# A change to a kernel

A Trainium2 kernel in Tile for eight cores. Each change is traced through the code before it is run; then its result is given, and at the end why.

## The inputs

From the reference program:

~~~python
D_MODEL = 1024
BATCH = 1
SEQ = 2048
DEPTH = 1
PLE_DIM = 256
RWKV_HEAD_DIM = 64
RWKV_WIDTH = D_MODEL // 2
RWKV_HEADS = RWKV_WIDTH // RWKV_HEAD_DIM
DECAY_LORA = 64
AAA_LORA = 64
GATE_LORA = 128
POOL_WINDOWS = (2, 4, 8, 16)
POOL_GROUPS = len(POOL_WINDOWS)
POOL_WIDTH = D_MODEL // 2
POOL_GROUP_DIM = POOL_WIDTH // POOL_GROUPS
N_BRANCHES = 2
D_FF = 4 * D_MODEL
RMS_EPS = 1e-6
GN_EPS = 64e-5
L2_EPS = 1e-12
RWKV_COLS = 3 * RWKV_WIDTH + DECAY_LORA + AAA_LORA + GATE_LORA
GATE_COLS = N_BRANCHES * D_MODEL
D_IN = RWKV_COLS + POOL_WIDTH + GATE_COLS
kernel_name = "hybrid_rwkv7_multipool_gated"
_first_inputs = setup_float32
~~~

## The kernel

This version passes the check below. Parts that the changes do not touch are left out, as marked.

~~~python
import math
from concourse import mybir
import concourse.bass as bass
import concourse.replica_groups as rg
F32 = mybir.dt.float32
BF = mybir.dt.bfloat16
H16 = mybir.dt.float16
U16 = mybir.dt.uint16
I32 = mybir.dt.int32
ALU = mybir.AluOpType
ACT = mybir.ActivationFunctionType
MUL, ADD, SUB, MAX = ALU.mult, ALU.add, ALU.subtract, ALU.max
T = 256
HALO = 16
D = 1024
NW = 11
CDEC = 0.5 * math.exp(-0.5)
def input_shard_spec():
    return {"p": (None, None, ("core_a", "core_b", "hbm"), None)}
def kernel(tc, ins, outs):
    nc = tc.nc
    out = outs[0]
    V, S, G_, PE = nc.vector, nc.scalar, nc.gpsimd, nc.tensor
# ... lines 24 to 26 left out
    with es:
# ... lines 28 to 30 left out
        cp = es.enter_context(tc.tile_pool(name="cp", bufs=1))
        def mmps(shape, dt=F32, tag="mm", bufs=3):
            return ps.tile(shape, dt, name="ps_" + tag, tag=tag, bufs=bufs)
        def scps(shape, dt=F32):
            return mmps(shape, dt, tag="sc", bufs=5)
        def chunk(ap2d, k0, nk, c0, ncol):
            t = wp.tile([128, nk, ncol], BF, name="w", tag="w")
            src = ap2d[k0 * 128:(k0 + nk) * 128, c0:c0 + ncol].rearrange("(k p) c -> p k c", p=128)
            nc.sync.dma_start(out=t[:], in_=src)
            return t
        x2d = ins["x"][0]
        x_own = cp.tile([128, 2, D], BF, name="x_own")
        x_halo = cp.tile([HALO, D], BF, name="x_halo")
        AQ, GQ = nc.scalar, nc.gpsimd
        tabl = cp.tile([128, 2], F32, name="tabl")
        V.memset(tabl[:], 0.0)
        S.activation(out=tabl[:, 0:1], in_=tabl[:, 1:2], func=ACT.Exp)
        mg_ = cp.tile([128, 8, T], BF, name="merged")
        warm = mg_[:, 0:2, :].rearrange("p a t -> p (a t)")
# ... lines 50 to 56 stand in the diff
        trf = cp.tile([128, 129], F32, name="trf")
        V.memset(trf[:], 1.0)
        G_.affine_select(out=idf[:], in_=idf[:], pattern=[[-1, 128]], compare_op=ALU.is_equal, fill=0.0, base=0, channel_multiplier=1)
        wps = mmps([128, 512])
        for q in range(14):
            PE.matmul(wps[:], lhsT=warm[:, 0:128], rhs=warm, start=True, stop=True)
# ... lines 63 to 79 stand in the diff
        wl = cp.tile([128, 512], BF, name="wl")
        wd = cp.tile([128, 512], BF, name="wd")
        wg = cp.tile([128, 512], BF, name="wg")
        V.memset(wd[64:128, :], 0.0)
        def param_rows(gi_, grp):
            prow = cp.tile([48, 128], BF, name=f"prow{gi_}")
            V.memset(prow[:], 0.0)
            off = 0
            for name, n, q in grp:
                src = ins[name][0]
                if name == "r_k":
                    src = src.rearrange("h n -> (h n)")
                q.dma_start(out=prow[off:off + n, :], in_=src.rearrange("(j p) -> j p", p=128))
                rows[name] = off + 48 * gi_
# ... lines 94 to 105 stand in the diff
        V.tensor_copy(ident[:], idf[:])
        id16 = cp.tile([128, 128], H16, name="id16")
        V.tensor_copy(id16[:], idf[:])
        cmat = cp.tile([128, 128], BF, name="cmat")
        bones = cp.tile([128, 128], BF, name="bones")
        V.memset(bones[:], 0.0)
        V.memset(bones[0:64, 0:64], 1.0)
        V.memset(bones[64:128, 64:128], 1.0)
        V.scalar_tensor_tensor(out=cmat[:], in0=bones[:], scalar=-1.0 / 64, in1=ident[:], op0=MUL, op1=ADD)
        bsel = cp.tile([128, 2], BF, name="bsel")
# ... lines 116 to 122 left out
        def rsqrt(v, pool, nm):
            shp = list(v.shape)
            y = pool.tile(shp, F32, name="rsy_" + nm, tag="rsy_" + nm, bufs=2)
            hv = pool.tile(shp, F32, name="rsh_" + nm, tag="rsh_" + nm, bufs=2)
            t = pool.tile(shp, F32, name="rst_" + nm, tag="rst_" + nm, bufs=2)
            V.tensor_scalar(out=y[:].bitcast(I32), in0=v.bitcast(I32), scalar1=-0.5, scalar2=1597463007.0, op0=MUL, op1=ADD)
            V.tensor_scalar(out=hv[:], in0=v, scalar1=-0.5, scalar2=None, op0=MUL)
            for it in range(2):
                V.tensor_tensor(out=t[:], in0=y[:], in1=hv[:], op=MUL)
                V.tensor_tensor(out=t[:], in0=t[:], in1=y[:], op=MUL)
                V.scalar_tensor_tensor(out=(v if it == 1 else y[:]), in0=t[:], scalar=1.5, in1=y[:], op0=ADD, op1=MUL)
# ... lines 134 to 141 stand in the diff
            PE.transpose(pp_[:], prows[gi_][:], ident[0:48, 0:48])
            V.tensor_copy(pvs[gi_][:], pp_[:])
        def parn(name, j, n):
            o = rows[name]
            return pvs[o // 48][:, o % 48 + j:o % 48 + j + n]
        def par(name, j):
            return parn(name, j, 1)
        def derived(name, n, s1, s2=None):
            t = cp.tile([128, n], F32, name="dv_" + name)
            if s2 is None:
                V.tensor_scalar(out=t[:], in0=parn(name, 0, n), scalar1=s1, scalar2=None, op0=MUL)
            else:
# ... lines 154 to 165 stand in the diff
        fp = es3.enter_context(tc.tile_pool(name="fp", bufs=1))
        thg = fp.tile([128, 16, T], H16, name="thg")
        m2 = fp.tile([128, 8, T], BF, name="m2")
        hT = fp.tile([128, 8, HALO + T], H16, name="hT")
        otT = fp.tile([128, 4, T], BF, name="otT")
        es2 = contextlib.ExitStack()
        es2.__enter__()
        bp = es2.enter_context(tc.tile_pool(name="poolb", bufs=1))
        rp = es2.enter_context(tc.tile_pool(name="rp", bufs=1))
        vv = rp.tile([128, 4, T], H16, name="vv")
# ... lines 176 to 182 stand in the diff
        rz = rp.tile([128, 4, T], H16, name="rz")
        k2 = rp.tile([128, 4, T], H16, name="k2")
        EI = rp.tile([128, 8, 128], F32, name="EI")
        xg = rp.tile([128, T], H16, name="xg")
        XR = rp.tile([128, 8, 768], H16, name="XR")
        TT = rp.tile([128, 16, 128], H16, name="TT")
        VT = rp.tile([128, 8, 2, 64], H16, name="VT")
        WU = rp.tile([128, 16, 128], H16, name="WU")
        BD = rp.tile([128, 2, 4, 128], H16, name="BD")
        BDT = rp.tile([128, 2, 4, 128], H16, name="BDT")
        PSI = rp.tile([128, 2, 4, 64], H16, name="PSI")
        XP = rp.tile([128, 4, 192], H16, name="XP")
        with tc.tile_pool(name="prepa", bufs=1) as pp:
            h = pp.tile([128, 2, D], H16, name="h")
            hh = pp.tile([HALO, D], H16, name="hh")
            junk = pp.tile([128, D], BF, name="junk")
            ss = pp.tile([128, 3], F32, name="ss")
            V.memset(ss[:], 1.0)
            junk2 = pp.tile([128, D], BF, name="junk2")
            S.activation(out=junk[:], in_=x_own[:, 0, :], func=ACT.Square, accum_out=ss[:, 0:1])
            V.scalar_tensor_tensor(out=junk2[:], in0=x_own[:, 1, :], scalar=1.0, in1=x_own[:, 1, :], op0=MUL, op1=MUL, accum_out=ss[:, 1:2])
            S.activation(out=junk[0:HALO, :], in_=x_halo[:], func=ACT.Square, accum_out=ss[0:HALO, 2:3])
            for c0, c1 in ((0, 2), (2, 3)):
                V.tensor_scalar(out=ss[:, c0:c1], in0=ss[:, c0:c1], scalar1=1.0 / D, scalar2=1e-6, op0=MUL, op1=ADD)
                G_.tensor_tensor(out=ss[:, c0:c1], in0=ss[:, c0:c1], in1=nh3[:, c0:c1], op=ALU.pow)
            hs = pp.tile([HALO, 1], F32, name="hs")
# ... lines 209 to 215 stand in the diff
                    PE.transpose(tp[:, HALO + i * 128:HALO + (i + 1) * 128], h[:, i, k * 128:(k + 1) * 128], id16[:])
                PE.transpose(tp[:, 0:HALO], hh[:, k * 128:(k + 1) * 128], id16[0:HALO, 0:HALO])
                if k % 2 == 0:
                    S.activation(out=hT[:, k, :], in_=tp[:], func=ACT.Copy, scale=par("g_mix", k))
                else:
                    V.tensor_scalar(out=hT[:, k, :], in0=tp[:], scalar1=par("g_mix", k), scalar2=None, op0=MUL)
        def zmm(w, half, n0, n):
            z = mmps([128, n])
            for k in range(8):
                PE.matmul(z[:], lhsT=w[:, k, half * 128:(half + 1) * 128], rhs=hT[:, k, n0:n0 + n], start=(k == 0), stop=(k == 7))
            return z
        def shifted(w, half, ct, dst):
            z = zmm(w, half, HALO - 1, T + 1)
# ... lines 229 to 269 stand in the diff
            shifted(w_lora, 0, 12, lw[:])
            S.activation(out=lwd[0:64, :], in_=lw[0:64, :], func=ACT.Tanh)
            dth = pp.tile([128, 2, 512], H16, name="dth")
            for c in range(2):
# ... lines 274 to 322 stand in the diff
        ctab = cp.tile([128, 8, 4, 16], F32, name="ctab")
        for gi, win in enumerate((2, 4, 8, 16)):
            V.memset(ctab[:, :, gi, :], 1.0 / win)
            V.tensor_scalar(out=ctab[:, 0, gi, :], in0=cnt[:], scalar1=1.0 / win, scalar2=None, op0=MAX)
        param_rows(1, (("b_gates", 16, GQ), ("pool_scale", 4, GQ), ("ln_x_w", 4, GQ), ("ln_x_b", 4, GQ), ("g_mlp", 8, GQ), ("g_ple", 8, GQ)))
# ... lines 328 to 379 stand in the diff
                return t[:, us, :].rearrange("p u (m x) -> p u m x", x=2 * b)
            def step1(li, hf):
                b = LEV[li]
                nb = 64 // b
                P1 = P1F[li]
                p1 = scps([128, 8, nb, b])
                for g in range(2):
                    us = slice(hf * 8 + g * 4, hf * 8 + g * 4 + 4)
                    for i in range(4):
                        u = hf * 8 + g * 4 + i
                        PE.matmul(p1[:, g * 4 + i, :, :], lhsT=GM[:, u, 0, :], rhs=lr(TM[:, u, :], b)[:, :, 0:b], start=True, stop=True)
                    V.copy_predicated(lr4(P1, us, b)[:, :, :, 0:b], mlev[:, 2 + li, :].rearrange("p (m i) -> p m i", i=b).unsqueeze(1).to_broadcast([128, 4, nb, b]), p1[:, g * 4:g * 4 + 4])
            def step2(li, g4):
# ... lines 393 to 395 left out
                us = slice(g4 * 4, g4 * 4 + 4)
                t2 = scps([128, 2, 4, nb, b])
                for i in range(4):
                    u = g4 * 4 + i
                    if li < 5:
                        PE.matmul(t2[:, 0, i, :, :], lhsT=TT[:, u, :], rhs=lr(P1[:, u, :], b)[:, :, 0:b], start=True, stop=True)
                    PE.matmul(t2[:, 1, i, :, :], lhsT=P1[:, u, :], rhs=lr(TT[:, u, :], b)[:, :, b:2 * b], start=True, stop=True)
                if li < 5:
                    if g4 % 2 == 0:
                        V.tensor_copy(lr4(TM, us, b)[:, :, :, 0:b], t2[:, 0])
                    else:
                        S.activation(out=lr4(TM, us, b)[:, :, :, 0:b], in_=t2[:, 0], func=ACT.Copy)
                S.activation(out=lr4(TT, us, b)[:, :, :, b:2 * b], in_=t2[:, 1], func=ACT.Copy)
            step1(0, 0)
# ... lines 410 to 416 stand in the diff
                    if li < 5:
                        step1(li + 1, hf)
            for g4 in range(4):
# ... lines 420 to 429 stand in the diff
                    cj = c * 4 + j
# ... lines 431 to 440 stand in the diff
                    V.tensor_tensor(out=BD[hs_, c, :, hs_], in0=f[hs_, :, 0:64], in1=el[hs_].to_broadcast([64, 4, 64]), op=MUL)
                V.tensor_tensor(out=PSI[:, c, :, :], in0=f[:, :, 64:128], in1=el.to_broadcast([128, 4, 64]), op=MUL)
                bt = scps([128, 4, 128], H16)
                for j in range(4):
                    PE.transpose(bt[:, j, :], BD[:, c, j, :], id16[:])
                S.activation(out=BDT[:, c, :, :], in_=bt[:], func=ACT.Copy)
            ft = scps([128, 4, 128])
            for j in range(4):
                PE.matmul(ft[:, j, :], lhsT=BD[:, 0, j, :], rhs=BDT[:, 1, j, :], start=True, stop=True)
# ... lines 450 to 454 left out
        with tc.tile_pool(name="post", bufs=1, reuse_waits="tile") as qp:
            with tc.collective(replica_groups=[list(range(8))], shared_outs=[XR[:]], sems=1) as cc:
                (recv,) = cc.sems
                inc = cc.remote_dma_broadcast_einops(XR[:], XP[:].rearrange("p j f -> p (j f)"), remote_sem=recv, repeat="R p f -> S p R f")
                cc.wait_inc(recv, inc, acquire=[XR[:]])
            if True:
# ... lines 461 to 484 left out
                for ch in range(4, 8):
                    w = chunk(w_in, 0, 8, 2304 + 256 * ch, 256)
                    for i in range(2):
                        z = zmm(w, i, HALO, T)
                        S.activation(out=thg[:, 2 * ch + i, :], in_=z[:], func=ACT.Tanh, scale=0.5, bias=hbg[:, 2 * ch + i:2 * ch + i + 1])
            for hf in range(2):
                w = chunk(w_in, 0, 8, 256 * hf, 256)
                for i in range(2):
                    shifted(w, i, 2 * hf + i, rz[:, 2 * hf + i, :])
# ... lines 494 to 511 stand in the diff
                        for j in range(0, 4, 2):
                            g = scps([128, 2, 2, 128])
                            for i in range(2):
                                rhs = AR[hs_, j + i, c, 1, :]
# ... lines 516 to 522 stand in the diff
                    q = scps([128, 4, 128])
                    yl = scps([128, 4, 128])
                    for j in range(4):
                        cj = c * 4 + j
                        for h_ in range(2):
                            hs_ = slice(h_ * 64, (h_ + 1) * 64)
                            u = unit(h_, c, j)
                            PE.matmul(q[hs_, j, :], lhsT=WU[:, u, 0:64], rhs=GM[:, u, 1, :], start=True, stop=True)
                            PE.matmul(yl[hs_, j, :], lhsT=WU[:, u, 64:128], rhs=GM[:, u, 1, :], start=True, stop=False)
# ... lines 532 to 557 left out
            for h_ in range(2):
                hs_ = slice(h_ * 64, (h_ + 1) * 64)
                V.tensor_copy(BDS[hs_, 0, :, hs_], s0[hs_, :, :])
                V.tensor_tensor(out=BDS[hs_, 1, :, hs_], in0=sm[hs_, :, :], in1=PSI[hs_, 0, :, :], op=ADD)
            yt = qp.tile([128, 4, T], H16, name="yt")
            ysq = qp.tile([128, 4, T], BF, name="ysq")
            for c in range(2):
                y = scps([128, 4, 128])
                for j in range(4):
# ... lines 567 to 585 stand in the diff
                    PE.matmul(mx[:], lhsT=pwt[:, gi, :], rhs=pooled[:, gi, :], start=True, stop=True)
                    S.activation(out=mixed[:, gi, :], in_=mx[:], func=ACT.Copy, scale=par("pool_scale", gi))
                for hf in range(2):
                    w = chunk(ins["w_out_b"][0], 0, 4, 512 * hf, 512)
                    for i in range(4):
                        ct = hf * 4 + i
# ... lines 592 to 598 left out
                for k in range(2):
                    tp = mmps([128, T], BF)
# ... lines 601 to 616 left out
        m1p_cm = tc.tile_pool(name="m1p", bufs=1, reuse_waits="tile")
        m1p = m1p_cm.__enter__()
        for hf in range(2):
# ... lines 620 to 630 left out
        lp = es.enter_context(tc.tile_pool(name="lp", bufs=1, reuse_waits="tile"))
        xT = lp.tile([128, 8, T], BF, name="xT")
        for k in range(8):
            tp = scps([128, T], BF)
# ... lines 635 to 683 left out
        G_.dma_start(out=gf[:], in_=ins["g_final"][:].partition_broadcast(128))
# ... lines 685 to 693 left out
        for i in range(2):
            for n in range(2):
                for q in range(4):
                    for hl, xx in enumerate((x1h, x1l)):
                        PE.matmul(y2[i][n][:, q * 128:(q + 1) * 128], lhsT=xx[:, 4 * n + q, i * 128:(i + 1) * 128], rhs=ident[:], start=(q == 0 and hl == 0), stop=False)
        w2 = []
        def ff2(i, ci):
            n, q = ci % 2, ci // 2
            for k in range(4):
                PE.matmul(y2[i][n][:], lhsT=uT[:, 4 * q + k, i * 128:(i + 1) * 128], rhs=w2[ci][:, k, :], start=False, stop=(q == 7 and k == 3))
        wpg = lp.tile([128, 8, D], H16, name="wpg")
# ... lines 705 to 711 stand in the diff
            V.tensor_scalar(out=sp[:, 2 * w:2 * w + 1], in0=sp[:, 2 * w:2 * w + 1], scalar1=1.0 / D, scalar2=1e-6, op0=MUL, op1=ADD)
            V.scalar_tensor_tensor(out=rs[:, w:w + 1], in0=sp[:, 2 * w + 1:2 * w + 2], scalar=1.0 / D, in1=sp[:, 2 * w:2 * w + 1], op0=MUL, op1=ADD)
            G_.tensor_tensor(out=rs[:, w:w + 1], in0=rs[:, w:w + 1], in1=nhalf[:, 0:1], op=ALU.pow)
        def ple(i):
            x2 = lp.tile([128, D], F32, name="x2", tag="x2", bufs=2)
            sp = lp.tile([128, 4], F32, name="sp", tag="sp", bufs=2)
            rs = lp.tile([128, 2], F32, name="rs", tag="rs", bufs=2)
            jk = lp.tile([128, 512], BF, name="jk", tag="jk", bufs=1)
# ... lines 720 to 728 left out
            for n in range(2):
                tp = scps([128, 4, 128], H16)
# ... lines 731 to 755 left out
            else:
                for q in range(NP[i]):
                    src = x3g[:, q * w_:(q + 1) * w_]
# ... lines 759 to 792 left out
~~~

## The check

Each version is built for the chip and then run in the instruction-level simulator with its race detector on. The run must end, and the outputs must be finite and agree with the reference within bounds. A version can fail by a data race, a semaphore race, a deadlock, NaN or inf, wrong values, a read of memory that it has not written, or a refusal by the build. The simulator fills memory that was never written with NaN and refuses most reads of bytes that still belong to an earlier tile. Tile gives a tile its slot at its first write; tiles of one tag take their slots in the order in which the code first writes them, while other ready work may be reordered; a deadlock over slots is found when the kernel is built.

## Change 1, to the kernel above

~~~diff
--- before.py
+++ after.py
@@ -50,7 +50,7 @@
         V.memset(warm, 0.0)
         idf = cp.tile([128, 128], F32, name="idf")
         V.memset(idf[:], 1.0)
-        mf = cp.tile([128, 256], F32, name="mf")
+        mf = cp.tile([128, 128], F32, name="mf")
         V.memset(mf[:], 1.0)
         mlf = cp.tile([128, 8, 64], F32, name="mlf")
         V.memset(mlf[:], 1.0)
@@ -63,17 +63,6 @@
         for i in range(2):
             nc.sync.dma_start(out=x_own[:, i, :], in_=x2d[bass.ds(pid * T + i * 128, 128), :])
         nc.sync.dma_start(out=x_halo[:], in_=x2d[bass.ds((pid * T + 2048 - HALO) % 2048, HALO), :])
-        for q in range(2):
-            G_.affine_select(out=mf[:, q * 128:(q + 1) * 128], in_=mf[:, q * 128:(q + 1) * 128], pattern=[[1, 128]],
-                             compare_op=ALU.is_ge, fill=0.0, base=q - 1, channel_multiplier=-1)
-        G_.affine_select(out=trf[:], in_=trf[:], pattern=[[1, 129]], compare_op=ALU.is_ge, fill=0.0, base=-1, channel_multiplier=-1)
-        G_.affine_select(out=mlf[:, 0, :], in_=mlf[:, 0, :], pattern=[[-2, 64]], compare_op=ALU.is_equal, fill=0.0, base=-1, channel_multiplier=1)
-        G_.affine_select(out=mlf[:, 1, :], in_=mlf[:, 1, :], pattern=[[-2, 64]], compare_op=ALU.is_equal, fill=0.0, base=0, channel_multiplier=1)
-        LEV = [2, 4, 8, 16, 32, 64]
-        for li, b in enumerate(LEV):
-            m = mlf[:, 2 + li, :].rearrange("p (m i) -> p m i", i=b)
-            G_.affine_select(out=m, in_=m, pattern=[[-2 * b, 64 // b], [0, b]], compare_op=ALU.is_ge, fill=0.0, base=-b, channel_multiplier=1)
-            G_.affine_select(out=m, in_=m, pattern=[[2 * b, 64 // b], [0, b]], compare_op=ALU.is_ge, fill=0.0, base=2 * b - 1, channel_multiplier=-1)
         w_in = ins["w_in"][0]
         rows = {}
         prows = []
@@ -94,12 +83,12 @@
                 off += n
             prows.append(prow)
         param_rows(0, (("g_mix", 8, AQ), ("mu_shift", 14, AQ), ("k_k", 4, AQ), ("a0", 4, nc.sync), ("k_a", 4, nc.sync), ("r_k", 4, nc.sync)))
+        w_lora = chunk(w_in, 0, 8, 1536, 256)
         w_k = [chunk(w_in, 0, 8, 512 + 256 * hf, 256) for hf in range(2)]
-        w_lora = chunk(w_in, 0, 8, 1536, 256)
         GQ.dma_start(out=wd[0:64, :], in_=ins["w_decay_up"][0])
         GQ.dma_start(out=wd[64:65, :], in_=ins["w0"][:])
         GQ.dma_start(out=wl[64:128, :], in_=ins["w_aaa_up"][0])
-        mg = cp.tile([128, 2, 128], U16, name="mg")
+        mg = cp.tile([128, 1, 128], U16, name="mg")
         mlev = cp.tile([128, 8, 64], U16, name="mlev")
         tri = cp.tile([128, 129], H16, name="tri")
         ident = cp.tile([128, 128], BF, name="ident")
@@ -134,8 +123,6 @@
         flag = cp.tile([128, 8], F32, name="flag")
         V.memset(flag[:], 1.0)
         V.memset(flag[:, 0:1], 0.0)
-        lnh = cp.tile([128, 1], F32, name="lnh")
-        V.memset(lnh[:], math.log(0.5))
         pvs = [cp.tile([128, 48], F32, name=f"pv{q}") for q in range(2)]
         def param_cols(gi_):
             pp_ = scps([128, 48], BF)
@@ -154,12 +141,6 @@
                 V.tensor_scalar(out=t[:], in0=parn(name, 0, n), scalar1=s1, scalar2=s2, op0=MUL, op1=ADD)
             return t
         param_cols(0)
-        omm = derived("mu_shift", 14, -1.0, 1.0)
-        nha0 = derived("a0", 4, -0.5)
-        tmk = derived("k_a", 4, -1.0, 2.0)
-        hrk = derived("r_k", 4, 0.5)
-        nka = cp.tile([128, 4], F32, name="nka")
-        V.tensor_scalar(out=nka[:], in0=parn("k_a", 0, 4), scalar1=-1.0, scalar2=None, op0=MUL)
         ppt = cp.tile([128, 2, D], BF, name="ppt")
         es3 = contextlib.ExitStack()
         es3.__enter__()
@@ -176,7 +157,6 @@
         AR = rp.tile([128, 4, 2, 2, 128], BF, name="AR")
         nbt = rp.tile([128, 4, T], BF, name="nbt")
         kt = rp.tile([128, 4, T], BF, name="kt")
-        gm = rp.tile([128, 4, T], H16, name="gm")
         bv = rp.tile([128, 4, T], F32, name="bv")
         GM = rp.tile([128, 16, 4, 128], H16, name="GM")
         TM = rp.tile([128, 16, 128], H16, name="TM")
@@ -209,7 +189,12 @@
             V.tensor_tensor(out=hs[:], in0=ss[0:HALO, 2:3], in1=flag[0:HALO, bass.ds(pid, 1)], op=MUL)
             for i in range(2):
                 V.tensor_scalar(out=h[:, i, :], in0=x_own[:, i, :], scalar1=ss[:, i:i + 1], scalar2=None, op0=MUL)
-            V.tensor_scalar(out=hh[:], in0=x_halo[:], scalar1=hs[:], scalar2=None, op0=MUL)
+            S.activation(out=hh[:], in_=x_halo[:], func=ACT.Copy, scale=hs[:])
+            omm = derived("mu_shift", 14, -1.0, 1.0)
+            nha0 = derived("a0", 4, -0.5)
+            tmk = derived("k_a", 4, -0.5, 1.0)
+            nka = cp.tile([128, 4], F32, name="nka")
+            V.tensor_scalar(out=nka[:], in0=parn("k_a", 0, 4), scalar1=-0.5, scalar2=None, op0=MUL)
             for k in range(8):
                 tp = mmps([128, HALO + T], H16)
                 for i in range(2):
@@ -229,41 +214,39 @@
             tmp = rp.tile([128, T], F32, name="shtmp", tag="shtmp", bufs=3)
             S.activation(out=tmp[:], in_=z[:, 0:T], func=ACT.Copy, scale=par("mu_shift", ct))
             V.scalar_tensor_tensor(out=dst, in0=z[:, 1:T + 1], scalar=omm[:, ct:ct + 1], in1=tmp[:], op0=MUL, op1=ADD)
-        V.tensor_copy(tri[:], trf[:])
-        V.tensor_copy(mg[:].rearrange("p q t -> p (q t)"), mf[:])
-        V.tensor_copy(mlev[:], mlf[:])
+        G_.affine_select(out=mf[:], in_=mf[:], pattern=[[1, 128]], compare_op=ALU.is_ge, fill=0.0, base=-1, channel_multiplier=-1)
+        G_.affine_select(out=trf[:], in_=trf[:], pattern=[[1, 129]], compare_op=ALU.is_ge, fill=0.0, base=-1, channel_multiplier=-1)
+        G_.affine_select(out=mlf[:, 0, :], in_=mlf[:, 0, :], pattern=[[-2, 64]], compare_op=ALU.is_equal, fill=0.0, base=-1, channel_multiplier=1)
+        G_.affine_select(out=mlf[:, 1, :], in_=mlf[:, 1, :], pattern=[[-2, 64]], compare_op=ALU.is_equal, fill=0.0, base=0, channel_multiplier=1)
+        LEV = [2, 4, 8, 16, 32, 64]
+        for li, b in enumerate(LEV):
+            m = mlf[:, 2 + li, :].rearrange("p (m i) -> p m i", i=b)
+            G_.affine_select(out=m, in_=m, pattern=[[-2 * b, 64 // b], [0, b]], compare_op=ALU.is_ge, fill=0.0, base=-b, channel_multiplier=1)
+            G_.affine_select(out=m, in_=m, pattern=[[2 * b, 64 // b], [0, b]], compare_op=ALU.is_ge, fill=0.0, base=2 * b - 1, channel_multiplier=-1)
+        G_.tensor_copy(tri[:], trf[:])
+        G_.tensor_copy(mg[:, 0, :], mf[:, 0:128])
+        G_.tensor_copy(mlev[:].rearrange("p a b -> p (a b)"), mlf[:].rearrange("p a b -> p (a b)"))
         identb = id16[:].unsqueeze(1).to_broadcast([128, 16, 128])
-        for q in range(16):
-            G_.memset(GM[:, q, :, :].rearrange("p b c -> p (b c)"), 0.0)
-        G_.memset(BD[:].rearrange("p a b c -> p (a b c)"), 0.0)
+        for q in range(8):
+            G_.memset(GM[:, 2 * q:2 * q + 2, 0:4:2, :], 0.0)
         for q in range(4):
+            G_.tensor_copy(TM[:, 4 * q:4 * q + 4, :], identb[:, 4 * q:4 * q + 4, :])
             G_.tensor_copy(TT[:, 4 * q:4 * q + 4, :], identb[:, 4 * q:4 * q + 4, :])
-            G_.tensor_copy(TM[:, 4 * q:4 * q + 4, :], identb[:, 4 * q:4 * q + 4, :])
-        def compact_sums(src):
-            n2 = scps([128, 2, 8])
+        def unit(h_, c, j):
+            return (j // 2) * 8 + h_ * 4 + c * 2 + j % 2
+        def compact_sums(src, js):
+            n2 = scps([128, 2, 2 * len(js)])
             for c in range(2):
-                for j in range(4):
-                    PE.matmul(n2[:, c, 2 * j:2 * j + 2], lhsT=src[:, j, c * 128:(c + 1) * 128], rhs=bsel[:], start=True, stop=True)
+                for q, j in enumerate(js):
+                    PE.matmul(n2[:, c, 2 * q:2 * q + 2], lhsT=src[:, j, c * 128:(c + 1) * 128], rhs=bsel[:], start=True, stop=True)
             return n2
-        def expand(src_bf, j):
-            e = scps([128, T])
-            for c in range(2):
-                PE.matmul(e[:, c * 128:(c + 1) * 128], lhsT=src_bf[:, c * 8 + 2 * j:c * 8 + 2 * j + 2, :].rearrange("p a b -> p (a b)"), rhs=ident[:], start=True, stop=True)
+        def expand(src_bf, js, nj):
+            e = scps([128, 2, T])
+            for i, j in enumerate(js):
+                for c in range(2):
+                    PE.matmul(e[:, i, c * 128:(c + 1) * 128], lhsT=src_bf[:, (c * nj + j) * 2:(c * nj + j) * 2 + 2, :].rearrange("p a b -> p (a b)"), rhs=ident[:], start=True, stop=True)
             return e
         with tc.tile_pool(name="prepb", bufs=1) as pp:
-            kz = pp.tile([128, 4, T], H16, name="kz")
-            sq = pp.tile([128, 4, T], BF, name="sq", tag="tmp2k", bufs=3)
-            for hf in range(2):
-                for i in range(2):
-                    j = 2 * hf + i
-                    shifted(w_k[hf], i, 4 + j, kz[:, j, :])
-                    S.activation(out=sq[:, j, :], in_=kz[:, j, :], func=ACT.Square, scale=par("k_k", j))
-            n2 = compact_sums(sq)
-            rnf = pp.tile([128, 2, 8], F32, name="rnf")
-            rnb = pp.tile([128, 16, 64], BF, name="rnb")
-            V.tensor_scalar(out=rnf[:], in0=n2[:], scalar1=1e-24, scalar2=None, op0=MAX)
-            rn16 = rnf[:].rearrange("p a b -> p (a b)")
-            rsqrt(rn16, pp, "kk")
             lw = pp.tile([128, T], H16, name="lw")
             lwd = pp.tile([128, T], H16, name="lwd")
             V.memset(lwd[64:128, :], 1.0)
@@ -274,49 +257,58 @@
                 u = scps([128, 512])
                 PE.matmul(u[:], lhsT=lwd[:, c * 128:(c + 1) * 128], rhs=wd[:], start=True, stop=True)
                 S.activation(out=dth[:, c, :], in_=u[:], func=ACT.Tanh, scale=0.5)
-            V.tensor_scalar(out=dth[:], in0=dth[:], scalar1=1.0, scalar2=None, op0=ADD)
-            V.tensor_copy(rnb[:], rn16.unsqueeze(2).to_broadcast([128, 16, 64]))
+                V.tensor_scalar(out=dth[:, c, :], in0=dth[:, c, :], scalar1=1.0, scalar2=None, op0=ADD)
             mth = pp.tile([128, 4, T], H16, name="mth")
+            EX = pp.tile([128, 8, 128], F32, name="EX")
+            EN = pp.tile([128, 8, 128], F32, name="EN")
+            mthm = pp.tile([128, 4, T], H16, name="mthm")
+            kz = pp.tile([128, 4, T], H16, name="kz")
+            kkz = pp.tile([128, 4, T], H16, name="kkz")
+            sq = pp.tile([128, 4, T], BF, name="sq")
+            kk = pp.tile([128, 4, T], H16, name="kk")
+            b2 = pp.tile([128, 4, T], H16, name="b2")
             for jj in range(2):
                 u = scps([128, 2, T])
                 for i in range(2):
                     j = 2 * jj + i
                     PE.matmul(u[:, i, :], lhsT=wl[64:128, j * 128:(j + 1) * 128], rhs=lw[64:128, :], start=True, stop=True)
                     S.activation(out=mth[:, j, :], in_=u[:, i, :], func=ACT.Tanh, scale=-0.5, bias=nha0[:, j:j + 1])
-            EX = pp.tile([128, 8, 128], F32, name="EX")
-            EN = pp.tile([128, 8, 128], F32, name="EN")
-            for j in range(4):
-                LL = scps([128, 2, 256])
-                for c in range(2):
-                    PE.matmul(LL[:, c, 0:129], lhsT=dth[:, c, j * 128:(j + 1) * 128], rhs=tri[:], start=True, stop=True)
-                S.activation(out=EX[:, 2 * j:2 * j + 2, :], in_=LL[:, :, 0:128], func=ACT.Exp, scale=-CDEC)
-                S.activation(out=EN[:, 2 * j:2 * j + 2, :], in_=LL[:, :, 1:129], func=ACT.Exp, scale=CDEC, bias=lnh[:])
-                S.activation(out=EI[:, 2 * j:2 * j + 2, :], in_=LL[:, :, 1:129], func=ACT.Exp, scale=-CDEC)
+                for j in (2 * jj, 2 * jj + 1):
+                    LL = scps([128, 2, 256])
+                    for c in range(2):
+                        PE.matmul(LL[:, c, 0:129], lhsT=dth[:, c, j * 128:(j + 1) * 128], rhs=tri[:], start=True, stop=True)
+                    S.activation(out=EX[:, 2 * j:2 * j + 2, :], in_=LL[:, :, 0:128], func=ACT.Exp, scale=-CDEC)
+                    S.activation(out=EN[:, 2 * j:2 * j + 2, :], in_=LL[:, :, 1:129], func=ACT.Exp, scale=CDEC)
+                    S.activation(out=EI[:, 2 * j:2 * j + 2, :], in_=LL[:, :, 1:129], func=ACT.Exp, scale=-CDEC)
+                P = slice(2 * jj, 2 * jj + 2)
+                V.tensor_scalar(out=mthm[:, P, :], in0=mth[:, P, :], scalar1=0.5, scalar2=-0.5, op0=MUL, op1=ADD)
+                for j in (2 * jj, 2 * jj + 1):
+                    V.tensor_scalar(out=k2[:, j, :], in0=mth[:, j, :], scalar1=nka[:, j:j + 1], scalar2=tmk[:, j:j + 1], op0=MUL, op1=ADD)
             ELC = EI[:, :, 127].rearrange("p (j c) -> p j c", c=2)
-            kk = pp.tile([128, 4, T], H16, name="kk")
-            for j in range(4):
-                e = expand(rnb, j)
-                V.scalar_tensor_tensor(out=kk[:, j, :], in0=kz[:, j, :], scalar=par("k_k", j), in1=e[:], op0=MUL, op1=MUL)
-            mthm = pp.tile([128, 4, T], H16, name="mthm")
-            V.tensor_scalar(out=mthm[:], in0=mth[:], scalar1=-1.0, scalar2=None, op0=ADD)
-            kk8 = kk[:].rearrange("p j (c t) -> p (j c) t", c=2)
-            V.tensor_tensor(out=AR[:, :, :, 0, :].rearrange("p j c t -> p (j c) t"), in0=kk8, in1=EX[:], op=MUL)
-            b2 = pp.tile([128, 4, T], H16, name="b2", tag="tmp2k", bufs=3)
-            V.tensor_tensor(out=b2[:], in0=mthm[:], in1=kk[:], op=MUL)
-            V.tensor_tensor(out=nbt[:].rearrange("p j (c t) -> p (j c) t", c=2), in0=b2[:].rearrange("p j (c t) -> p (j c) t", c=2), in1=EN[:], op=MUL)
-            for j in range(4):
-                S.activation(out=k2[:, j, :], in_=mth[:, j, :], func=ACT.Identity, scale=nka[:, j:j + 1], bias=tmk[:, j:j + 1])
-            V.tensor_tensor(out=k2[:], in0=k2[:], in1=kz[:], op=MUL)
-            V.tensor_tensor(out=kt[:].rearrange("p j (c t) -> p (j c) t", c=2), in0=k2[:].rearrange("p j (c t) -> p (j c) t", c=2), in1=EN[:], op=MUL)
-            for hf in range(2):
-                w = chunk(w_in, 0, 8, 1024 + 256 * hf, 256)
+            def cv(t, P):
+                return t[:, P, :].rearrange("p j (c t) -> p (j c) t", c=2)
+            for jj in range(2):
+                P = slice(2 * jj, 2 * jj + 2)
+                E8 = slice(4 * jj, 4 * jj + 4)
                 for i in range(2):
-                    shifted(w, i, 8 + 2 * hf + i, vv[:, 2 * hf + i, :])
-            shifted(w_lora, 1, 13, xg[:])
-            S.activation(out=xg[:], in_=xg[:], func=ACT.Tanh, scale=0.5)
-            V.tensor_scalar(out=xg[:], in0=xg[:], scalar1=0.5, scalar2=0.5, op0=MUL, op1=ADD)
-        def unit(h_, c, j):
-            return h_ * 8 + c * 4 + j
+                    j = 2 * jj + i
+                    shifted(w_k[jj], i, 4 + j, kz[:, j, :])
+                    V.tensor_scalar(out=kkz[:, j, :], in0=kz[:, j, :], scalar1=par("k_k", j), scalar2=None, op0=MUL)
+                    V.tensor_tensor(out=sq[:, j, :], in0=kkz[:, j, :], in1=kkz[:, j, :], op=MUL)
+                n2 = compact_sums(sq, (2 * jj, 2 * jj + 1))
+                rnf = pp.tile([128, 2, 4], F32, name="rnf", tag="rnf", bufs=2)
+                rnb = pp.tile([128, 8, 64], BF, name="rnb", tag="rnb", bufs=2)
+                V.tensor_scalar(out=rnf[:], in0=n2[:], scalar1=1e-24, scalar2=None, op0=MAX)
+                rn8 = rnf[:].rearrange("p a b -> p (a b)")
+                rsqrt(rn8, pp, "kk")
+                V.tensor_copy(rnb[:], rn8.unsqueeze(2).to_broadcast([128, 8, 64]))
+                V.tensor_tensor(out=k2[:, P, :], in0=k2[:, P, :], in1=kz[:, P, :], op=MUL)
+                V.tensor_tensor(out=cv(kt, P), in0=cv(k2, P), in1=EN[:, E8, :], op=MUL)
+                e = expand(rnb, (0, 1), 2)
+                V.tensor_tensor(out=kk[:, P, :], in0=kkz[:, P, :], in1=e[:], op=MUL)
+                V.tensor_tensor(out=AR[:, P, :, 0, :].rearrange("p j c t -> p (j c) t"), in0=cv(kk, P), in1=EX[:, E8, :], op=MUL)
+                V.tensor_tensor(out=b2[:, P, :], in0=mthm[:, P, :], in1=kk[:, P, :], op=MUL)
+                V.tensor_tensor(out=cv(nbt, P), in0=cv(b2, P), in1=EN[:, E8, :], op=MUL)
         cnt = cp.tile([128, 16], F32, name="cnt")
         G_.iota(cnt[:], pattern=[[1, 16]], base=1, channel_multiplier=0, allow_small_or_imprecise_dtypes=True)
         V.reciprocal(cnt[:], cnt[:])
@@ -328,52 +320,73 @@
         GQ.dma_start(out=wg[:], in_=ins["w_gate_up"][0])
         param_cols(1)
         hbg = derived("b_gates", 16, 0.5)
-        with tc.tile_pool(name="inv", bufs=1, reuse_waits="tile") as ip:
-            def preset():
-                t = ip.tile([128, 16, 128], H16, name="P1F", tag="P1F", bufs=4)
+        if True:
+            xrf = XR[:].rearrange("p r f -> p (r f)")
+            pbuf = [xrf[:, 2048 * q:2048 * q + 2048].rearrange("p (u t) -> p u t", u=16) for q in range(3)]
+            pbuf.append(mg_[:].rearrange("p a t -> p (a t)").bitcast(H16).rearrange("p (u t) -> p u t", u=16))
+            TK = [ppt[:].rearrange("p a t -> p (a t)")[:, 1024 * q:1024 * q + 1024].rearrange("p (u t) -> p u t", u=8) for q in range(2)]
+            TK.append(otT[:].rearrange("p a t -> p (a t)").rearrange("p (u t) -> p u t", u=8))
+            X2 = m2[:, 0:4, :].rearrange("p a t -> p (a t)").bitcast(H16).rearrange("p (u t) -> p u t", u=8)
+            def preset(li):
+                t = pbuf[li % 4]
                 for q in range(4):
                     G_.tensor_copy(t[:, 4 * q:4 * q + 4, :], identb[:, 4 * q:4 * q + 4, :])
                 return t
-            P1F = [preset() for _ in range(3)]
-            TK = ip.tile([128, 8, 3, 128], BF, name="TK")
-            X2 = ip.tile([128, 8, 128], H16, name="X2")
-            for h_ in range(2):
-                hs_ = slice(h_ * 64, (h_ + 1) * 64)
+            P1F = [preset(q) for q in range(3)]
+            def gram(jp):
+                us = slice(8 * jp, 8 * jp + 8)
                 tA = scps([128, 8, 64])
-                for c in range(2):
-                    for j in range(4):
-                        PE.matmul(tA[:, c * 4 + j, :], lhsT=AR[hs_, j, c, 0, :], rhs=nbt[hs_, j, c * 128:(c + 1) * 128:2], start=True, stop=True)
-                V.copy_predicated(TM[:, h_ * 8:h_ * 8 + 8, 0::2], mlev[:, 0, :].unsqueeze(1).to_broadcast([128, 8, 64]), tA[:])
                 tB = scps([128, 8, 64])
-                for c in range(2):
-                    for j in range(4):
-                        PE.matmul(tB[:, c * 4 + j, :], lhsT=nbt[hs_, j, c * 128:(c + 1) * 128], rhs=AR[hs_, j, c, 0, 1::2], start=True, stop=True)
-                V.copy_predicated(TT[:, h_ * 8:h_ * 8 + 8, 1::2], mlev[:, 1, :].unsqueeze(1).to_broadcast([128, 8, 64]), tB[:])
-                for c in range(2):
-                    for j in range(0, 4, 2):
+                for which, tX, tgt, ml in ((0, tA, TM[:, us, 0::2], 0), (1, tB, TT[:, us, 1::2], 1)):
+                    for h_ in range(2):
+                        hs_ = slice(h_ * 64, (h_ + 1) * 64)
+                        for c in range(2):
+                            for i in range(2):
+                                j = 2 * jp + i
+                                nb_ = nbt[hs_, j, c * 128:(c + 1) * 128]
+                                if which == 0:
+                                    PE.matmul(tX[:, h_ * 4 + c * 2 + i, :], lhsT=AR[hs_, j, c, 0, :], rhs=nbt[hs_, j, c * 128:(c + 1) * 128:2], start=True, stop=True)
+                                else:
+                                    PE.matmul(tX[:, h_ * 4 + c * 2 + i, :], lhsT=nb_, rhs=AR[hs_, j, c, 0, 1::2], start=True, stop=True)
+                    V.copy_predicated(tgt, mlev[:, ml, :].unsqueeze(1).to_broadcast([128, 8, 64]), tX[:])
+                for h_ in range(2):
+                    hs_ = slice(h_ * 64, (h_ + 1) * 64)
+                    for c in range(2):
                         g = scps([128, 2, 2, 128])
                         for i in range(2):
-                            rhs = AR[hs_, j + i, c, 0, :]
-                            PE.matmul(g[:, i, 0, :], lhsT=nbt[hs_, j + i, c * 128:(c + 1) * 128], rhs=rhs, start=True, stop=True)
-                            PE.matmul(g[:, i, 1, :], lhsT=kt[hs_, j + i, c * 128:(c + 1) * 128], rhs=rhs, start=True, stop=True)
-                        u = unit(h_, c, j)
+                            j = 2 * jp + i
+                            rhs = AR[hs_, j, c, 0, :]
+                            PE.matmul(g[:, i, 0, :], lhsT=nbt[hs_, j, c * 128:(c + 1) * 128], rhs=rhs, start=True, stop=True)
+                            PE.matmul(g[:, i, 1, :], lhsT=kt[hs_, j, c * 128:(c + 1) * 128], rhs=rhs, start=True, stop=True)
+                        u = unit(h_, c, 2 * jp)
                         V.copy_predicated(GM[:, u:u + 2, 0:4:2, :], mg[:, 0, :].unsqueeze(1).unsqueeze(1).to_broadcast([128, 2, 2, 128]), g[:])
-            for c in range(2):
-                vps = scps([128, 4, 128])
-                for j in range(4):
-                    PE.matmul(vps[:, j, :], lhsT=vv[:, j, c * 128:(c + 1) * 128], rhs=cmat[:], start=True, stop=True)
-                S.activation(out=VT[:, c * 4:c * 4 + 4, :, :].rearrange("p j h v -> p j (h v)"), in_=vps[:], func=ACT.Copy)
-                for j in range(4):
-                    tp = scps([128, 3, 128], BF)
-                    PE.transpose(tp[:, 0, :], nbt[:, j, c * 128:(c + 1) * 128], ident[:])
-                    PE.transpose(tp[:, 1, :], kt[:, j, c * 128:(c + 1) * 128], ident[:])
-                    PE.transpose(tp[:, 2, :], AR[:, j, c, 0, :], ident[:])
-                    S.activation(out=TK[:, c * 4 + j, :, :], in_=tp[:], func=ACT.Copy)
-                x2 = scps([128, 4, 128])
-                for j in range(4):
-                    for h_ in range(2):
-                        PE.matmul(x2[:, j, h_ * 64:(h_ + 1) * 64], lhsT=GM[:, unit(h_, c, j), 2, :], rhs=VT[:, c * 4 + j, h_, :], start=True, stop=True)
-                S.activation(out=X2[:, c * 4:c * 4 + 4, :], in_=x2[:], func=ACT.Copy)
+            def values():
+                for hf in range(2):
+                    w = chunk(w_in, 0, 8, 1024 + 256 * hf, 256)
+                    for i in range(2):
+                        shifted(w, i, 8 + 2 * hf + i, vv[:, 2 * hf + i, :])
+                shifted(w_lora, 1, 13, xg[:])
+                S.activation(out=xg[:], in_=xg[:], func=ACT.Tanh, scale=0.5)
+                V.tensor_scalar(out=xg[:], in0=xg[:], scalar1=0.5, scalar2=0.5, op0=MUL, op1=ADD)
+            def token_major():
+                for c in range(2):
+                    vps = scps([128, 4, 128])
+                    for j in range(4):
+                        PE.matmul(vps[:, j, :], lhsT=vv[:, j, c * 128:(c + 1) * 128], rhs=cmat[:], start=True, stop=True)
+                    S.activation(out=VT[:, c * 4:c * 4 + 4, :, :].rearrange("p j h v -> p j (h v)"), in_=vps[:], func=ACT.Copy)
+                    for q in range(3):
+                        tp = scps([128, 4, 128], BF)
+                        for j in range(4):
+                            src = (nbt[:, j, c * 128:(c + 1) * 128], kt[:, j, c * 128:(c + 1) * 128], AR[:, j, c, 0, :])[q]
+                            PE.transpose(tp[:, j, :], src, ident[:])
+                        S.activation(out=TK[q][:, c * 4:c * 4 + 4, :], in_=tp[:], func=ACT.Copy)
+                    x2 = scps([128, 4, 128])
+                    for j in range(4):
+                        for h_ in range(2):
+                            PE.matmul(x2[:, j, h_ * 64:(h_ + 1) * 64], lhsT=GM[:, unit(h_, c, j), 2, :], rhs=VT[:, c * 4 + j, h_, :], start=True, stop=True)
+                    S.activation(out=X2[:, c * 4:c * 4 + 4, :], in_=x2[:], func=ACT.Copy)
+            gram(0)
+            gram(1)
             def lr(ap, b):
                 return ap.rearrange("p (m x) -> p m x", x=2 * b)
             def lr4(t, us, b):
@@ -410,7 +423,10 @@
             step1(0, 1)
             for li in range(6):
                 if li + 3 < 6:
-                    P1F.append(preset())
+                    P1F.append(preset(li + 3))
+                if li == 1:
+                    values()
+                    token_major()
                 for hf in range(2):
                     step2(li, 2 * hf)
                     step2(li, 2 * hf + 1)
@@ -420,10 +436,11 @@
                 wu = scps([128, 4, 128])
                 for i in range(4):
                     u = g4 * 4 + i
-                    h_, cj = u // 8, u % 8
-                    PE.matmul(wu[:, i, 0:64], lhsT=TT[:, u, :], rhs=TK[:, cj, 2, h_ * 64:(h_ + 1) * 64], start=True, stop=True)
+                    h_, cj = u // 4 % 2, u // 2 % 2 * 4 + u // 8 * 2 + u % 2
+                    PE.matmul(wu[:, i, 0:64], lhsT=TT[:, u, :], rhs=TK[2][:, cj, h_ * 64:(h_ + 1) * 64], start=True, stop=True)
                     PE.matmul(wu[:, i, 64:128], lhsT=TT[:, u, :], rhs=X2[:, cj, h_ * 64:(h_ + 1) * 64], start=True, stop=True)
                 S.activation(out=WU[:, g4 * 4:g4 * 4 + 4, :], in_=wu[:], func=ACT.Copy)
+            G_.memset(BD[:].rearrange("p a b c -> p (a b c)"), 0.0)
             for c in range(2):
                 f = scps([128, 4, 128])
                 for j in range(4):
@@ -431,10 +448,10 @@
                     for h_ in range(2):
                         hs_ = slice(h_ * 64, (h_ + 1) * 64)
                         u = unit(h_, c, j)
-                        PE.matmul(f[hs_, j, 0:64], lhsT=TK[:, cj, 0, hs_], rhs=WU[:, u, 0:64], start=True, stop=False)
+                        PE.matmul(f[hs_, j, 0:64], lhsT=TK[0][:, cj, hs_], rhs=WU[:, u, 0:64], start=True, stop=False)
                         PE.matmul(f[hs_, j, 0:64], lhsT=ident[:, hs_], rhs=ident[:, hs_], start=False, stop=True)
-                        PE.matmul(f[hs_, j, 64:128], lhsT=TK[:, cj, 0, hs_], rhs=WU[:, u, 64:128], start=True, stop=False)
-                        PE.matmul(f[hs_, j, 64:128], lhsT=TK[:, cj, 1, hs_], rhs=VT[:, cj, h_, :], start=False, stop=True)
+                        PE.matmul(f[hs_, j, 64:128], lhsT=TK[0][:, cj, hs_], rhs=WU[:, u, 64:128], start=True, stop=False)
+                        PE.matmul(f[hs_, j, 64:128], lhsT=TK[1][:, cj, hs_], rhs=VT[:, cj, h_, :], start=False, stop=True)
                 el = ELC[:, :, c].unsqueeze(2)
                 for h_ in range(2):
                     hs_ = slice(h_ * 64, (h_ + 1) * 64)
@@ -494,18 +511,24 @@
             V.tensor_tensor(out=AR[:, :, :, 1, :].rearrange("p j c t -> p (j c) t"), in0=rz[:].rearrange("p j (c t) -> p (j c) t", c=2), in1=EI[:], op=MUL)
             with tc.issue_after(last_mm.ins if hasattr(last_mm, 'ins') else last_mm):
                 prod = qp.tile([128, 4, T], H16, name="prod")
+                V.tensor_tensor(out=prod[:], in0=rz[:], in1=k2[:], op=MUL)
+                bnr = qp.tile([128, 4, 128], BF, name="bnr")
                 for j in range(4):
-                    V.scalar_tensor_tensor(out=prod[:, j, :], in0=rz[:, j, :], scalar=hrk[:, j:j + 1], in1=k2[:, j, :], op0=MUL, op1=MUL)
+                    V.tensor_scalar(out=bnr[:, j, :], in0=bones[:], scalar1=par("r_k", j), scalar2=None, op0=MUL)
                 for jj in range(2):
                     e = scps([128, 2, T])
-                    PE.matmul(e[:], lhsT=bones[:], rhs=prod[:, 2 * jj:2 * jj + 2, :], start=True, stop=True)
+                    for i in range(2):
+                        PE.matmul(e[:, i, :], lhsT=bnr[:, 2 * jj + i, :], rhs=prod[:, 2 * jj + i, :], start=True, stop=True)
                     V.tensor_tensor(out=bv[:, 2 * jj:2 * jj + 2, :], in0=e[:], in1=vv[:, 2 * jj:2 * jj + 2, :], op=MUL)
+                gmw = EI[:].rearrange("p a t -> p (a t)").rearrange("p (j t) -> p j t", j=4)
+                gmb = qp.tile([128, 4, T], F32, name="gmb")
                 for jj in range(2):
                     e = scps([128, 2, T])
                     for i in range(2):
                         j = 2 * jj + i
                         PE.matmul(e[:, i, :], lhsT=wg[:, j * 128:(j + 1) * 128], rhs=xg[:], start=True, stop=True)
-                    S.activation(out=gm[:, 2 * jj:2 * jj + 2, :], in_=e[:], func=ACT.Copy)
+                        S.activation(out=gmw[:, j, :], in_=e[:, i, :], func=ACT.Copy, scale=par("ln_x_w", j))
+                        V.scalar_tensor_tensor(out=gmb[:, j, :], in0=bv[:, j, :], scalar=par("ln_x_b", j), in1=e[:, i, :], op0=ADD, op1=MUL)
                 for h_ in range(2):
                     hs_ = slice(h_ * 64, (h_ + 1) * 64)
                     for c in range(2):
@@ -516,7 +539,9 @@
                                 PE.matmul(g[:, i, 0, :], lhsT=nbt[hs_, j + i, c * 128:(c + 1) * 128], rhs=rhs, start=True, stop=True)
                                 PE.matmul(g[:, i, 1, :], lhsT=kt[hs_, j + i, c * 128:(c + 1) * 128], rhs=rhs, start=True, stop=True)
                             u = unit(h_, c, j)
-                            V.copy_predicated(GM[:, u:u + 2, 1:4:2, :], mg[:, 1, :].unsqueeze(1).unsqueeze(1).to_broadcast([128, 2, 2, 128]), g[:])
+                            S.activation(out=GM[:, u:u + 2, 1:4:2, :], in_=g[:], func=ACT.Copy)
+                            G_.affine_select(out=GM[:, u:u + 2, 1:4:2, :], in_=GM[:, u:u + 2, 1:4:2, :], pattern=[[0, 2], [0, 2], [1, 128]],
+                                             compare_op=ALU.is_ge, fill=0.0, base=0, channel_multiplier=-1)
                 QT = qp.tile([128, 8, 128], H16, name="QT")
                 YL = qp.tile([128, 8, 128], F32, name="YL")
                 for c in range(2):
@@ -567,19 +592,20 @@
                     PE.matmul(y[:, j, :], lhsT=BDS[:, c, j, :], rhs=QT[:, c * 4 + j, :], start=True, stop=True)
                 V.tensor_tensor(out=yt[:, :, c * 128:(c + 1) * 128], in0=y[:], in1=YL[:, c * 4:c * 4 + 4, :], op=ADD)
             S.activation(out=ysq[:], in_=yt[:], func=ACT.Square)
-            n2 = compact_sums(ysq)
+            yn = qp.tile([128, 4, T], F32, name="yn")
+            V.tensor_tensor(out=yn[:], in0=yt[:], in1=gmw, op=MUL)
+            n2 = compact_sums(ysq, range(4))
             gnf = qp.tile([128, 2, 8], F32, name="gnf")
             gnb = qp.tile([128, 16, 64], BF, name="gnb")
             V.tensor_scalar(out=gnf[:], in0=n2[:], scalar1=1.0 / 64, scalar2=64e-5, op0=MUL, op1=ADD)
             gn16 = gnf[:].rearrange("p a b -> p (a b)")
             rsqrt(gn16, qp, "gn")
             V.tensor_copy(gnb[:], gn16.unsqueeze(2).to_broadcast([128, 16, 64]))
-            yn = qp.tile([128, 4, T], F32, name="yn")
-            for j in range(4):
-                e = expand(gnb, j)
-                V.scalar_tensor_tensor(out=yn[:, j, :], in0=yt[:, j, :], scalar=par("ln_x_w", j), in1=e[:], op0=MUL, op1=MUL)
-                V.scalar_tensor_tensor(out=yn[:, j, :], in0=yn[:, j, :], scalar=par("ln_x_b", j), in1=bv[:, j, :], op0=ADD, op1=ADD)
-                V.tensor_tensor(out=otT[:, j, :], in0=yn[:, j, :], in1=gm[:, j, :], op=MUL)
+            for jj in range(2):
+                P = slice(2 * jj, 2 * jj + 2)
+                e = expand(gnb, (2 * jj, 2 * jj + 1), 4)
+                V.tensor_tensor(out=yn[:, P, :], in0=yn[:, P, :], in1=e[:], op=MUL)
+                V.tensor_tensor(out=otT[:, P, :], in0=yn[:, P, :], in1=gmb[:, P, :], op=ADD)
             with tc.issue_after(last_mm.ins if hasattr(last_mm, 'ins') else last_mm):
                 for gi in range(4):
                     mx = mmps([128, T])
@@ -705,7 +731,7 @@
         for k in range(8):
             wt = lp.tile([128, D], BF, name="wt", tag="wt", bufs=2)
             G_.dma_start(out=wt[:], in_=ins["w_ple_gate"][0, k * 128:(k + 1) * 128, :])
-            V.tensor_scalar(out=wpg[:, k, :], in0=wt[:], scalar1=par("g_ple", k), scalar2=None, op0=MUL)
+            G_.tensor_scalar(out=wpg[:, k, :], in0=wt[:], scalar1=par("g_ple", k), scalar2=None, op0=MUL)
         nhalf = lp.tile([128, 2], F32, name="nhalf")
         V.memset(nhalf[:], -0.5)
         def rstd(sp, rs, w):
~~~

### Trace

1. Hunks in order.
- `mf` shrinks to [128,128].
- The mask selects move out of the head.
- `w_lora` is chunked before `w_k`; `mg` becomes [128,1,128].
- `lnh` is dropped. The derived parameters move, with `tmk` and `nka` halved; `gm` is dropped.
- `hh` moves to the scalar engine.
- Masks are built after `shifted`. `GM` is zeroed only in slots 0 and 2. `unit` is renumbered; `compact_sums` and `expand` take lists.
- prepb is reordered.
- The `inv` pool is replaced by views of `XR`, `mg_`, `ppt`, `otT`, `m2`. `gram`, `values`, `token_major` appear.
- `wu` decodes the new unit. The `BD` memset moves.
- The gate goes into `EI` as `gmw`, plus `gmb`; slots 1 and 3 of `GM` are masked by `affine_select`.
- The group-norm tail is regrouped; the `wpg` scaling goes to gpsimd.

2. Mask sizes. Does anything still read `mg[:, 1, :]`? Its one printed reader was the `copy_predicated` into `GM[:, u:u + 2, 1:4:2, :]`, and that line is gone. `mg[:, 0, :]` comes from `mf` with base -1, so t > p, as q=0 gave before. `mlev` is copied flat, 512 elements to 512. These are SBUF gpsimd operations, legal there.

3. Weight tiles. `w_lora` is taken first, and its second half is read in `values()` after two later chunks of tag `w`. Could its slot be demanded too early? The `bufs` of `wp` is on left-out lines. Both `w_k` tiles are finished before `values()`, so two slots are free for its chunks if slots come from the free pool. Nothing printed forces a cycle.

4. Halving. Old `nbt` = (mth-1)·kk·(0.5·exp). New `mthm` = 0.5·mth-0.5, with EN lacking the 0.5: equal. Old k2 = (-ka·mth+2-ka)·kz with the 0.5 in EN; new k2 is half of that with full EN, so `kt` is equal. `prod` used 0.5·r_k with the old k2; `bnr` uses r_k with the halved one. `bnr` scales rows of `bones`, the contraction channel, so the sum is the same.

5. Lists. For jj=1, `compact_sums(sq, (2, 3))` writes n2[:, c, 0:2] and [2:4] of [128,2,4]. `expand(rnb, (0, 1), 2)` reads from (c·2+j)·2: 0, 2 for c=0 and 4, 6 for c=1, inside 8. For `gnb`, nj=4 gives 0..14 of 16. `e` is 2·256·4 = 2048 bytes, one bank.

6. Units. (h,c,j) maps to (j//2)·8+h·4+c·2+j%2. For u=0: h=0, cj=0. For u=7: h=1, c=1, j=1, and `cj` = 4+0+1 = 5, right. For u=15: h=1, cj = 4+2+1 = 7, right. `gram` writes h·4+c·2+i into `us` = 8·jp.., which agrees. Lines 532 to 557 are unseen.

7. Borrowed buffers. `XR` holds 8·768 = 6144 = 3·2048 elements, so three `pbuf`s fit; `mg_` gives 2048. `preset(4)` reuses `pbuf[0]` at li=1, after step2 of li=0; `preset(5)` reuses `pbuf[1]` at li=2, after li=1. `ppt`, `otT` and half of `m2` hold 2·1024, 1024 and 1024 elements. Could a peer's broadcast hit `XR` while it is still `P1F`? It is declared in `shared_outs=[XR[:]]`, and the collective's ready signals are what peers wait for, so the local accesses stand before them.

8. PSUM in `gram`. Old code allocated `tA` and `tB` inside `for h_`, so each tile received products from one half of the rows. The new code allocates `tA = scps([128, 8, 64])` once per `jp`, then loops h_. For jp=0, which=0:
- h_=0 writes tX[:, 0..3, :] with `lhsT=AR[0:64, ...]`, the row tile at 0.
- h_=1 writes tX[:, 4..7, :] with `lhsT=AR[64:128, ...]`, the row tile at 64.

tA is 8·64·4 = 2048 bytes, exactly one bank, and all 128 output partitions are written by both halves.

9. Does anything order the fourth matmul (h_=0, c=1, i=1) and the fifth (h_=1, c=0, i=0)? Both sit on the tensor queue, contract over 64 rows in disjoint row groups, and may run in the array together. The Trainium skill's PSUM page says that different row tiles cannot access one bank at the same time, that software must synchronise them, and that the chip answers with a collision or silently wrong sums. Queue order starts them in order without holding the second until the first has drained. The columns are disjoint, 0..255 against 256..511, but a collision goes by bank and quadrant. No semaphore or different-engine access lies between them; the `copy_predicated` reading the tile comes after all eight. `tB` repeats this, and so does jp=1. The finding: an unordered same-bank write pair, four times.

10. Do other PSUM tiles mix row tiles? `g` in `gram` is allocated inside `for h_` and `for c`, so each has one half. In `u`, every lhsT is `wl[64:128]`. `f`, `wu`, `x2`, `expand` and `bnr` contract over all 128 rows. The `tp` with `hh` mixes 16 rows with a full 128-row transpose; those row groups overlap, so the two cannot run side by side as disjoint tiles. Only `tA` and `tB` mix disjoint halves.

11. The slot 1 and 3 masking. `S.activation(out=GM[:, u:u + 2, 1:4:2, :], in_=g[:], func=ACT.Copy)` writes unmasked values as fp16. For s > t the factor is exp(CDEC·(L_s-L_t)), with CDEC about 0.303 and up to 2 per step, so above 65504 is possible with fast decay; the old predicated copy never stored those. `affine_select` with base 0 keeps t >= p and fills 0, so the inf would be replaced. Whether one arises depends on the inputs. It is possible, and later than step 9.

12. Tail. `gmw` overwrites `EI` after AR[...,1,:] and the `ELC` readers, tracked as one tile. (yt·w·gate)·e + (bv+b)·gate equals the old product. Slots 1 and 3 of `GM` are fully written before `q` and `yl` read them.

13. Weighing. The algebra, indices and borrowed buffers hold. The row-tile sharing of `tA` and `tB` is present on every schedule that keeps the matmuls adjacent, and is met in `gram(0)`, before the fp16 question. The forecast is a PSUM bank conflict between two matmuls that nothing orders.

Verdict before the run: it fails with a data race (chance of passing: 20 in 100).

### Result

The version failed with a data race.

~~~text
concourse.bass_interp.WorkerRaceCondition: Worker process crashed during simulation: 1 (exit code 1), 2 (exit code 1), 3 (exit code 1), 4 (exit code 1), 5 (exit code 1), 6 (exit code 1), 7 (exit code 1), 8 (exit code 1)
Worker 1 raised bass_rust.PsumBankConflict: PSUM bank conflict (core 0): PE WRITE(ps_sc_566) and the earlier PE WRITE(ps_sc_566) both use PSUM bank 6, partitions 0-31, and nothing orders them: the earlier instruction is PE instruction #336 and engine PE is only synchronized with PE instructions through #290. PSUM collision: two Tensor Engine matmuls from different row tiles (stationary operands at SBUF partitions 0 and 64, tiling mode 64x128) write the same PSUM bank quadrant (partitions 0-127 and 0-127) without ordering. The PE array runs different row tiles of one tiling mode concurrently; o [cut]
Prior Instruction I-571 :  PE Matmult out=[dt.float32@ps_sc_566_set+192:[[512, 128], [1, 64]]] in=[dt.bfloat16@nbt_210_set+384:[[1024, 64], [2, 64]], dt.bfloat16@AR_209_set+768:[[2048, 64], [1, 128]]] start_tensor_calc=True stop_tensor_calc=True tile_size=(64, 128) tile_position=(0, 0) ldweights=False  layer=timed_kernel
Current Instruction I-572 :  PE Matmult out=[dt.float32@ps_sc_566_set+256:[[512, 128], [1, 64]]] in=[dt.bfloat16@nbt_210_set+65536:[[1024, 64], [2, 64]], dt.bfloat16@AR_209_set+131072:[[2048, 64], [1, 128]]] start_tensor_calc=True stop_tensor_calc=True tile_size=(64, 128) tile_position=(64, 0) ldweights=False  layer=timed_kernel
Prior Instruction Traceback:
File "kernel.py", line 388, in kernel
gram(0)
File "kernel.py", line 348, in gram
PE.matmul(tX[:, h_ * 4 + c * 2 + i, :], lhsT=AR[hs_, j, c, 0, :], rhs=nbt[hs_, j, c * 128:(c + 1) * 128:2], start=True, stop=True)
~~~

## Trying a fix

Step 9 found this fault: the cut message names `ps_sc_566`, I-571 at +192 (column 3·64, `tile_position=(0, 0)`) and I-572 at +256 (column 4·64, `(64, 0)`), both in bank 6. Each row half needs its own PSUM tile, as before the change; `tB` needs it too.

~~~diff
--- before.py
+++ after.py
@@ -335,10 +335,9 @@
             P1F = [preset(q) for q in range(3)]
             def gram(jp):
-                us = slice(8 * jp, 8 * jp + 8)
-                tA = scps([128, 8, 64])
-                tB = scps([128, 8, 64])
-                for which, tX, tgt, ml in ((0, tA, TM[:, us, 0::2], 0), (1, tB, TT[:, us, 1::2], 1)):
+                for which, tgt in ((0, TM), (1, TT)):
                     for h_ in range(2):
                         hs_ = slice(h_ * 64, (h_ + 1) * 64)
+                        us = slice(8 * jp + 4 * h_, 8 * jp + 4 * h_ + 4)
+                        tX = scps([128, 4, 64])
                         for c in range(2):
                             for i in range(2):
@@ -346,8 +345,8 @@
                                 nb_ = nbt[hs_, j, c * 128:(c + 1) * 128]
                                 if which == 0:
-                                    PE.matmul(tX[:, h_ * 4 + c * 2 + i, :], lhsT=AR[hs_, j, c, 0, :], rhs=nbt[hs_, j, c * 128:(c + 1) * 128:2], start=True, stop=True)
+                                    PE.matmul(tX[:, c * 2 + i, :], lhsT=AR[hs_, j, c, 0, :], rhs=nbt[hs_, j, c * 128:(c + 1) * 128:2], start=True, stop=True)
                                 else:
-                                    PE.matmul(tX[:, h_ * 4 + c * 2 + i, :], lhsT=nb_, rhs=AR[hs_, j, c, 0, 1::2], start=True, stop=True)
-                    V.copy_predicated(tgt, mlev[:, ml, :].unsqueeze(1).to_broadcast([128, 8, 64]), tX[:])
+                                    PE.matmul(tX[:, c * 2 + i, :], lhsT=nb_, rhs=AR[hs_, j, c, 0, 1::2], start=True, stop=True)
+                        V.copy_predicated(tgt[:, us, which::2], mlev[:, which, :].unsqueeze(1).to_broadcast([128, 4, 64]), tX[:])
                 for h_ in range(2):
                     hs_ = slice(h_ * 64, (h_ + 1) * 64)
~~~

Each `tX` now receives four products from one row half, and a reused slot waits for the copy that read it. The destination 8·jp + 4·h_ + 2·c + i equals `unit`. A tile takes 1024 bytes, still one bank of the five `sc` slots, and is released at once, so no cycle over slots arises. Remaining risks are faults the first hid: fp16 overflow before `affine_select`, unit numbering in lines 532 to 557, and the borrowed buffers. They leave passing more likely than not. Chance of passing: 77 in 100.

The patched version produced NaN or inf.

~~~text
concourse.bass_interp.WorkerFailure: Worker process crashed during simulation: 1 (exit code 1), 3 (exit code 1), 4 (exit code 1), 5 (exit code 1), 6 (exit code 1), 7 (exit code 1), 8 (exit code 1)
Worker 1 raised bass_rust.NonfiniteError: GM_213 has 20356 nonfinite elements, 31.060791015625%
(The other workers' errors are in this exception's `raised`, and on stderr.)
~~~

### A second try, on top of the first

The first fault is gone; one that it hid now shows, the one step 11 called possible. 31.06% of 65536 elements is 20356, and 65536 is 128·2·2·128, the size of one write to `GM[:, u:u + 2, 1:4:2, :]`. The activation that the change put there stores all of `g` as fp16. For columns before the row the decay factor grows up to exp(0.303·2·127), about exp(77), finite in fp32 but above 65504. The check stops when the later `affine_select` reads those values, before it can replace them. A repair can mask before the fp16 store. `tri[:, 1:129]` is already 1 where t >= p and 0 elsewhere, since `trf` has base -1, so one product suffices, without a memset or second mask. The other printed Gram writes, `TM`, `TT` and slots 0 and 2, are predicated.

~~~diff
--- before.py
+++ after.py
@@ -539,7 +539,5 @@
                                 PE.matmul(g[:, i, 1, :], lhsT=kt[hs_, j + i, c * 128:(c + 1) * 128], rhs=rhs, start=True, stop=True)
                             u = unit(h_, c, j)
-                            S.activation(out=GM[:, u:u + 2, 1:4:2, :], in_=g[:], func=ACT.Copy)
-                            G_.affine_select(out=GM[:, u:u + 2, 1:4:2, :], in_=GM[:, u:u + 2, 1:4:2, :], pattern=[[0, 2], [0, 2], [1, 128]],
-                                             compare_op=ALU.is_ge, fill=0.0, base=0, channel_multiplier=-1)
+                            V.tensor_tensor(out=GM[:, u:u + 2, 1:4:2, :].rearrange("p a b t -> p (a b) t"), in0=g[:].rearrange("p a b t -> p (a b) t"), in1=tri[:, 1:129].unsqueeze(1).to_broadcast([128, 4, 128]), op=MUL)
                 QT = qp.tile([128, 8, 128], H16, name="QT")
                 YL = qp.tile([128, 8, 128], F32, name="YL")
~~~

The product is formed in fp32 from finite values, so every masked entry is zero before it is stored as fp16, and kept entries carry decays of at most one. All of slots 1 and 3 is written, so no memset is needed. The slots lie 256 elements apart across both units, so (a b) merges as it does for `AR`. What stays open is the unit order in lines 532 to 557 and any later fault that this one hid; passing is likely. Chance of passing: 83 in 100.

The patched version passed the check.

The runs confirm both faults: the conflict in `gram` went with the first patch, the nonfinite write to `GM` with the second, and the outputs now agree. The patched version was not run on a chip. The first patch removes the bank conflict and adds no needless order. The second keeps nonfinite values out of `GM`, where the check refused them. In the old lines `affine_select` would have put 0 in place of each of them before `q` and `yl` read the slots, so the runs do not show that those values would have harmed a chip's result. It gives up the shared `tA` and `tB`, so the Vector engine makes twice as many predicated copies there, and masks slots 1 and 3 instead of the Scalar engine and GpSimd. No other printed place needs mending.

## Why change 1 failed

The deciding rule is that row tiles of one mode run concurrently and queue order does not protect a shared bank quadrant; disjoint columns do not help. It comes from the PSUM and TensorE pages of the Trainium skill. Before the change, `tA` and `tB` were allocated inside `for h_`, which protected these lines.

A chip would likely be harmed too: the PSUM page measured error 1004 for two row tiles at four or more fp32 columns per matmul, and here there are 64. This kernel was not run on a chip.

The second fault has its own rule, and it is the check's: a select that reads a nonfinite value is refused, even where it would replace that value. So where a discarded value can turn nonfinite in the stored type, a mask that reads the stored values comes too late; one that acts before or in the narrowing store avoids this. The old `copy_predicated` did so, because it stored selected elements alone.

The trace in hindsight. Steps 8 and 9 decided the first failure. Step 11 named the second as possible and put it later than step 9, which is where it appeared. The step leaned on `affine_select` to replace the values, but the check refused them before that.

Two details are false, and neither bears on the verdict. Step 10's "In `u`, every lhsT is `wl[64:128]`" is false of the `u` in the loop that fills `dth`: its lhsT is `lwd[:, c * 128:(c + 1) * 128]`, all 128 rows, so it mixes no halves either. Step 3 counts two later chunks of tag `w` before the second half of `w_lora` is read; there are four, the two of `w_k` and the two in `values()`. Step 10's "Only `tA` and `tB` mix disjoint halves" could be checked by reading for the printed lines alone.

Steps 3 and 6 rested on left-out lines, as they said. The failing version was built before it ran, and a deadlock over slots is found at the build, so that already settled the question of step 3. The run ended in `gram(0)` and did not settle the unit order. The patched version passed with the same unit order, and its values agree.

To carry over. When matmul loops are regrouped so that one PSUM tile collects products from different row tiles, such as operands at partitions 0 and 64, check that something beyond queue order stands between their writes to one bank and quadrant, even at disjoint columns. When a predicated copy becomes a plain store with a mask after it, check that the discarded values fit the stored type, because a mask that reads nonfinite values is refused before it can act.
